# A change to a kernel

A Trainium2 kernel in raw Bass for eight cores. Each change is traced through the code before it is run; then its result is given, and at the end why.

## The inputs

From the reference program:

~~~python
D_MODEL = 1024
BATCH = 8
SEQ = 2048
DEPTH = 2
GRID_W = 64
CTX_LEN = 256
HEAD_DIM = 64
D_MIX = D_MODEL
A_WIDTH = D_MIX // 4
B_WIDTH = 3 * D_MIX // 8
C_WIDTH = D_MIX - A_WIDTH - B_WIDTH
A_BLOCKS = A_WIDTH // HEAD_DIM
B_HEADS = B_WIDTH // HEAD_DIM
C_HEADS = C_WIDTH // HEAD_DIM
CONV_W = 4
CONV_PAD_LEFT = 2
LRU_C = 8.0
GLA_RANK = 16
GLA_TAU = 16.0
CHUNK = 64
D_FF = 4 * D_MODEL
POS_BASE = 10000.0
EPS = 1e-6
SPLIT_SIZES = [A_WIDTH] * 2 + [B_WIDTH] * 4 + [GLA_RANK] + [C_WIDTH] * 4 + [C_HEADS] * 4
D_IN = sum(SPLIT_SIZES)
def setup_inputs(seed: int = 0) -> dict:
    key = jax.random.key(seed)
    ks = jax.random.split(key, 24)
    def nrm(k, shape, s):
        return s * jax.random.normal(k, shape, jnp.float32)
    x = nrm(ks[0], (BATCH, SEQ, D_MODEL), 1.0)
    c = nrm(ks[1], (BATCH, D_MODEL), 1.0)
    ctx = nrm(ks[2], (BATCH, CTX_LEN, D_MODEL), 1.0)
    c_ctx = nrm(ks[3], (D_MODEL,), 1.0)
    ada_w = nrm(ks[4], (DEPTH, D_MODEL, 6 * D_MODEL), D_MODEL ** -0.5)
    ada_b = nrm(ks[5], (DEPTH, 6 * D_MODEL), 0.01)
    norm1_g = 1.0 + nrm(ks[6], (DEPTH, D_MODEL), 0.02)
    norm2_g = 1.0 + nrm(ks[7], (DEPTH, D_MODEL), 0.02)
    w_in = nrm(ks[8], (DEPTH, D_MODEL, D_IN), D_MODEL ** -0.5)
    conv_w = nrm(ks[9], (DEPTH, CONV_W, A_WIDTH), CONV_W ** -0.5)
    conv_b = nrm(ks[10], (DEPTH, A_WIDTH), 0.01)
    lru_gate_w = nrm(ks[11], (DEPTH, 2, 2, A_BLOCKS, HEAD_DIM, HEAD_DIM), HEAD_DIM ** -0.5)
    lru_gate_b = nrm(ks[12], (DEPTH, 2, 2, A_WIDTH), 0.01)
    p = jax.random.uniform(ks[13], (DEPTH, 2, A_WIDTH), jnp.float32, 0.9, 0.999)
    lru_lambda = jnp.log(p) - jnp.log1p(-p)
    gla_w2 = nrm(ks[14], (DEPTH, 2, GLA_RANK, B_WIDTH), GLA_RANK ** -0.5)
    gla_b2 = 2.0 + nrm(ks[15], (DEPTH, 2, B_WIDTH), 0.1)
    i_bias = nrm(ks[16], (DEPTH, 2, C_HEADS), 0.1)
    f_bias = jnp.linspace(3.0, 6.0, C_HEADS, dtype=jnp.float32) + nrm(ks[17], (DEPTH, 2, C_HEADS), 0.1)
    mlstm_gate_b = jnp.stack([i_bias, f_bias], axis=2)
    head_norm_g = 1.0 + nrm(ks[18], (DEPTH, D_MIX), 0.02)
    w_out = nrm(ks[19], (DEPTH, D_MIX, D_MODEL), D_MIX ** -0.5)
    mlp_w1 = nrm(ks[20], (DEPTH, D_MODEL, D_FF), D_MODEL ** -0.5)
    mlp_w2 = nrm(ks[21], (DEPTH, D_FF, D_MODEL), D_FF ** -0.5)
    final_g = 1.0 + nrm(ks[22], (D_MODEL,), 0.02)
    return {"x": x, "c": c, "ctx": ctx, "c_ctx": c_ctx, "ada_w": ada_w, "ada_b": ada_b,
            "norm1_g": norm1_g, "norm2_g": norm2_g, "w_in": w_in, "conv_w": conv_w, "conv_b": conv_b,
            "lru_gate_w": lru_gate_w, "lru_gate_b": lru_gate_b, "lru_lambda": lru_lambda,
            "gla_w2": gla_w2, "gla_b2": gla_b2, "mlstm_gate_b": mlstm_gate_b, "head_norm_g": head_norm_g,
            "w_out": w_out, "mlp_w1": mlp_w1, "mlp_w2": mlp_w2, "final_g": final_g}
~~~

## The kernel

This version passes the check below. Parts that the changes do not touch are left out, as marked.

~~~python
import math
import numpy as np
import concourse.bass as bass
import concourse.mybir as mybir
from concourse.bass_utils import run_bass_kernel_spmd
F32 = mybir.dt.float32
BF16 = mybir.dt.bfloat16
I32 = mybir.dt.int32
AF = mybir.ActivationFunctionType
ALU = mybir.AluOpType
D = 1024
TL = 2048
TC = 256
T = TL + TC
NCH = T // 128
DEPTH = 2
# ... lines 17 to 92 left out
class Sig:
# ... lines 94 to 98 left out
    def up(self, *key):
        self.n += 1
        self.counts[key] = self.n
        return self.sem, 1
    def landed(self, *key):
        self.n += 16
        self.counts[key] = self.n
        return self.sem, 16
    def at(self, *key):
        return self.sem, (self.counts[key] if self.strict else self.counts.get(key, 0))
class Slots:
    def __init__(self):
        self.by = {}
    def swap(self, slot, sig, *key):
        old = self.by.get(slot)
        self.by[slot] = (sig, key)
# ... lines 115 to 118 left out
CHUNKS = [(0, 256, 1)] + [(256 + 512 * i, 512, 0) for i in range(4)]
GROUPS = 8
ORDERS = [list(range(NCH)), [1, 0] + list(range(NCH - 1, 1, -1))]
PASSES = [[(0, 768, [(0, 256, 1), (256, 512, 0)])] + [(t, 768, [(t, 384, 0), (t + 384, 384, 0)]) for t in (768, 1536)],
          [(t, 768, [(t, 384, 0), (t + 384, 384, 0)]) for t in (256, 1024)] + [(1792, 512, [(1792, 512, 0)])]]
# ... lines 124 to 129 stand in the diff
    nc = bass.Bass('TRN2', target_bir_lowering=False)
    def din(name, shape):
        return nc.dram_tensor(name, list(shape), F32, kind='ExternalInput').ap()
    x_d = din('x', [TL, D]); ctx_d = din('ctx', [TC, D]); cc_d = din('cc', [128, 16])
    adaw_d = din('ada_w', [DEPTH, D, 6 * D]); win_d = din('w_in', [DEPTH, D, DIN])
    wg24_d = din('wg24', [DEPTH, D, 120]); sel_d = din('sel', [128, 12 * 128]); gatew_d = din('gatew', [DEPTH, 128, 8 * 128])
    w2_d = din('gla_w2', [DEPTH, 2, 16, 384]); wout_d = din('w_out', [DEPTH, D, D])
    w1_d = din('mlp_w1', [DEPTH, D, DFF]); wm2_d = din('mlp_w2', [DEPTH, DFF, D])
    prm_d = din('prm', [DEPTH, 128, NPRM]); fg_d = din('fg', [128, D]); cst_d = din('cst', [128, NCST])
# ... lines 139 to 143 left out
    at = [base]
    size = {F32: 4, BF16: 2, I32: 4}
    def tile(name, cols, dt=F32, off=None):
        if off is None:
            off = at[0]
            at[0] = off + (cols * size[dt] + 31) // 32 * 32
        assert off + cols * size[dt] <= nc.sbuf_usable_end, (name, off)
        return nc.alloc_sbuf_tensor_at(name, [128, cols], dt, offset=off)[:, :], off
    def v3(ap, b):
        return ap.rearrange('p (a b) -> p a b', b=b)
    def sig(name):
        return Sig(nc, name, counts, strict)
    IDf, _ = tile('IDf', 128)
    CB_, _ = tile('CB', 7 * 128, BF16); CB = v3(CB_, 128)
    IDb, MASKF, MASKB, ONESb, BLK64, EAb, EBb = [CB[:, i, :] for i in range(7)]
    MASKS = [MASKF, MASKB]
    PRM_, _ = tile('PRM', DEPTH * NPRM); PRM = v3(PRM_, NPRM)
    CCT, _ = tile('CCT', 16)
    CCb_, _ = tile('CCb', 16, BF16); CCb = v3(CCb_, 2)
    MOD_, _ = tile('MOD', DEPTH * 96); MOD = MOD_.rearrange('p (l a b) -> p l a b', l=DEPTH, b=2)
    A1_, _ = tile('A1', DEPTH * 16); A1 = A1_.rearrange('p (l a b) -> p l a b', l=DEPTH, b=2)
    A2_, _ = tile('A2', DEPTH * 16); A2 = A2_.rearrange('p (l a b) -> p l a b', l=DEPTH, b=2)
    EPSC, _ = tile('EPSC', 4)
    KAP_, _ = tile('KAP', DEPTH * 8); KAP = KAP_.rearrange('p (l a b) -> p l a b', l=DEPTH, b=2)
    NB_, _ = tile('NB', DEPTH * 18); NB = v3(NB_, 18)
    SS, _ = tile('SS', 4)
    SEL_, _ = tile('SEL', 12 * 128, BF16); SEL = v3(SEL_, 128)
    Wl_, _ = tile('Wl', 8 * 16, BF16); Wl = v3(Wl_, 16)
    W2_, _ = tile('W2', 768, BF16); W2 = W2_[0:16]
    BUF = [tile('BUF%d' % i, 8 * T, BF16) for i in range(2)]
    STREAM = [v3(b[0], T) for b in BUF]
    R = at[0]
    psum = nc.alloc_psum_tensor('psum', [128, 4096], F32)
    def ps(off, n, dt=F32, np_=128):
        if dt == F32:
            return psum[0:np_, off:off + n]
        return psum[0:np_, off:off + (n + 1) // 2].bitcast(dt)[:, 0:n]
    XP = psum[:, 256:256 + T]
    def prm(l, name, i=0):
        o, _ = PC[name]
        return PRM[:, l, o + i:o + i + 1]
    at[0] = R
    H2_, h2_off = tile('H2', 8 * 768, BF16); H2 = v3(H2_, 768)
    A1X, _ = tile('A1X', 8 * 768, BF16)
    RING = [tile('RING%d' % i, 4096, BF16)[0] for i in range(NR)]
    XT1_, _ = tile('XT1', 8 * 768)
    TM = [tile('TM%d' % i, 512)[0] for i in range(2)]
    TN = [tile('TN%d' % i, 512)[0] for i in range(2)]
    RS, _ = tile('RS', 768)
    XT0_, _ = tile('XT0', 8 * 768)
    XT = [v3(XT0_, 768), v3(XT1_, 768)]
    MIXEND = at[0]
    WO_, wo_off = tile('WO', 8 * D, BF16); WO = v3(WO_, D)
    A1Y = [tile('A1Y%d' % i, 24 * 768, BF16, BUF[i][1])[0] for i in range(2)]
    LASTB = v3(tile('LASTB', 4 * T, F32, BUF[(DEPTH - 1 + 1) % 2][1])[0], T // 2)
# ... lines 199 to 204 left out
    at[0] = h2_off
    Wx = [v3(tile('Wx%d' % i, 1024, BF16)[0], 128) for i in range(2)]
    Wga = [v3(tile('Wga%d' % i, 1024, BF16)[0], 128) for i in range(2)]
# ... lines 208 to 214 stand in the diff
        t, off = tile('XC%d' % a, T); XC.append(t)
        Ha.append(tile('Ha%d' % a, T, F32, off)[0])
        t, off = tile('XCb%d' % a, T, BF16); XCb.append(t)
        SQA.append(tile('SQA%d' % a, T, BF16, off)[0])
    RA = [tile('RA%d' % d, T)[0] for d in range(2)]
    IM = [tile('IM%d' % d, T)[0] for d in range(2)]
    E2 = [tile('E2%d' % i, 512)[0] for i in range(2)]
# ... lines 222 to 227 stand in the diff
    VA_, _ = tile('VA', T, BF16); VA = v3(VA_, 128)
    VB_, _ = tile('VB', T, BF16); VB = v3(VB_, 128)
    OUT, _ = tile('OUT', T); PL, _ = tile('PL', T)
    QDs = [tile('QD%d' % i, T, BF16)[0] for i in range(2)]
    KDs = [tile('KD%d' % i, T, BF16)[0] for i in range(2)]
    KTs = [v3(tile('KT0', T, BF16, qb_off)[0], 128), v3(tile('KT1', T, BF16, kb_off)[0], 128)]
    DECs = [tile('DEC%d' % i, NCH)[0] for i in range(2)]
# ... lines 235 to 243 left out
    at[0] = R + 12544
    XL_, _ = tile('XL', 8 * T); XL = v3(XL_, T)
    RSs = [tile('RSs%d' % i, 512)[0] for i in range(2)]
    TMPs = [tile('TMP%d' % i, 512)[0] for i in range(3)]
    CST, _ = tile('CST', NCST)
    PIDX = CST[:, 896:897]; RIDX = CST[:, 897:929]; CIDX = CST[:, 929:993]
    POSR_, _ = tile('POSR', 4 * 32); POSR = v3(POSR_, 32)
    POSC_, _ = tile('POSC', 4 * 64); POSC = v3(POSC_, 64)
    FRQ, _ = tile('FRQ', 2)
    PTI, _ = tile('PTI', 64, I32); PTF, _ = tile('PTF', 64); PTA = [tile('PTA%d' % i, 64)[0] for i in range(8)]
    assert at[0] <= wo_off + 4096
    at[0] = wo_off + 4096
# ... lines 256 to 263 stand in the diff
    d_aw = [sig('d_aw%d' % i) for i in range(3)]
    d_sel = sig('d_sel'); d_w2g = sig('d_w2g'); d_wl = sig('d_wl'); d_w24 = sig('d_w24'); d_gw = sig('d_gw')
    d_wx = [sig('d_wx%d' % i) for i in range(2)]; d_wga = [sig('d_wga%d' % i) for i in range(2)]
    d_wb = {(i, n): sig('d_wb%d%s' % (i, n)) for i in range(2) for n in 'qkvg'}
    d_wo = sig('d_wo'); d_bg = [sig('d_bg%d' % i) for i in range(DEPTH)]; d_ring = [sig('d_ring%d' % i) for i in range(NR)]
    d_out = [sig('d_out%d' % i) for i in range(2)]
    pe_x = sig('pe_x'); pe_ada = sig('pe_ada'); pe_norm = sig('pe_norm'); pe_lr = sig('pe_lr')
    pe_ga = sig('pe_ga'); pe_gp = sig('pe_gp'); pe_mlp = sig('pe_mlp'); pe_fin = sig('pe_fin')
    v_load = sig('v_load'); v_ada = sig('v_ada'); v_norm = sig('v_norm'); v_lr = sig('v_lr')
    v_ga = sig('v_ga'); v_gp = sig('v_gp'); v_mlp = sig('v_mlp'); v_fin = sig('v_fin')
# ... lines 274 to 279 stand in the diff
        return a_ga if g < 2 else a_gp
    def grp_pe(g):
        return pe_ga if g < 2 else pe_gp
    def kind_of(g):
# ... lines 284 to 291 left out
    def sync_program(e):
        e.dma_start(out=CST, in_=cst_d).then_inc(*d_cst.landed())
        for l in range(DEPTH):
            e.dma_start(out=PRM[:, l, :], in_=prm_d[l]).then_inc(*d_prm.landed(l))
        e.dma_start(out=CCT, in_=cc_d).then_inc(*d_cc.landed())
        for it in range(NCH):
            if it >= 3:
                e.wait_ge(*pe_x.at(it - 3, 1))
            src = ctx_d[it * 128:(it + 1) * 128, :] if it < 2 else x_d[(it - 2) * 128:(it - 1) * 128, :]
            e.dma_start(out=ST[it % 3], in_=src).then_inc(*d_st[it % 3].landed(it))
        for c, (t0, n, _) in enumerate(CHUNKS):
# ... lines 303 to 323 left out
    def tensor_program(e):
        banks = Slots()
        def take(b, *freed):
            free(e, banks.swap(b, *freed))
        def chain(out, pairs):
            for i, (lhsT, rhs) in enumerate(pairs):
                inst = e.matmul(out, lhsT=lhsT, rhs=rhs, start=(i == 0), stop=(i == len(pairs) - 1))
            return inst
        e.wait_ge(*d_cst.at())
        e.wait_ge(*v_load.at('cb'))
        for it in range(NCH):
            e.wait_ge(*d_st[it % 3].at(it))
            for half in range(2):
                b = (it * 2 + half) % 4
                take(b, v_load, 'x', it, half)
                for q in range(4):
                    k = half * 4 + q
                    inst = e.transpose(ps(b * 512 + q * 128, 128), ST[it % 3][:, k * 128:(k + 1) * 128], IDf)
# ... lines 342 to 353 left out
        def turn():
# ... lines 355 to 357 left out
            for q in range(4):
                inst = e.transpose(ps(7 * 512 + q * 2, 2), MR[j % 2][0:2, q * 128:(q + 1) * 128], IDf[0:2, 0:2])
# ... lines 360 to 366 left out
                chain(ps(c % 4 * 512, n), [(BLK64, SQ[:, t0:t0 + n])]).then_inc(*pe.up('hn', l, g, c))
        ada(4)
        turn()
        for c, (t0, n, _) in enumerate(CHUNKS):
# ... lines 371 to 374 left out
        for l in range(DEPTH):
            HT = STREAM[l % 2]; Y = STREAM[(l + 1) % 2]
            def proj(W, M, c):
                t0, n, _ = CHUNKS[c]
                return [(W[:, k, 0:M], HT[:, k, t0:t0 + n]) for k in range(8)]
# ... lines 380 to 383 left out
                chain(ps(c % 4 * 512, n, np_=16), proj(Wl, 16, c)).then_inc(*pe_lr.up('lr', l, c))
# ... lines 385 to 400 left out
            def lru_gates(a, blocks):
                for c, (t0, n, _) in enumerate(CHUNKS):
                    e.wait_ge(*g_ga.at('xcb', l, a, c))
                    for d in range(2):
                        for w in range(2):
                            b = d * 2 + w
                            take(b, a_ga, 'sr' if w == 0 else 'si', l, a, c, d)
                            chain(ps(b * 512, n), [(GW[:, a * 4 + d * 2 + w, :], XCb[a][:, t0:t0 + n])]).then_inc(*pe_ga.up('r' if w == 0 else 'i', l, a, c, d))
# ... lines 409 to 418 left out
            if l == 0:
                ada(5)
            lru_gates(1, [0, 0, 0, 0, 0])
            if l == 0:
# ... lines 423 to 429 stand in the diff
                    b = u[0] % 4
                    u[0] += 1
                    take(b, *freed)
                    return b * 512
                wb = WB[g % 2]
                e.wait_ge(*d_wb[g % 2, 'q'].at(l, g))
                for c, (t0, n, _) in enumerate(CHUNKS):
                    b = nxt(a_gp, 'q', l, g, c)
                    chain(ps(b, n), proj(wb['q'], 128, c)).then_inc(*pe_gp.up('q', l, g, c))
                e.wait_ge(*d_wb[g % 2, 'k'].at(l, g))
                for c, (t0, n, _) in enumerate(CHUNKS):
                    b = nxt(v_gp, 'k', l, g, c)
                    chain(ps(b, n), proj(wb['k'], 128, c)).then_inc(*pe_gp.up('k', l, g, c))
                e.wait_ge(*d_wb[g % 2, 'v'].at(l, g))
                for cb in range(0, NCH, 4):
                    b = nxt(v_gp, 'v1', l, g, cb)
                    for c in range(cb, min(cb + 4, NCH)):
                        inst = chain(ps(b + (c - cb) * 128, 128), [(HT[:, k, c * 128:(c + 1) * 128], wb['v'][:, k, :]) for k in range(8)])
                    inst.then_inc(*pe_gp.up('v', l, g, cb))
# ... lines 449 to 468 left out
                for d in range(2):
                    for cb in range(0, NCH, 4):
# ... lines 471 to 475 left out
                        for c in range(cb, min(cb + 4, NCH)):
                            inst = e.transpose(ps(b, 512, BF16)[:, (c - cb) * 128:(c - cb + 1) * 128], KDs[d][:, c * 128:(c + 1) * 128], IDb)
# ... lines 478 to 485 left out
                    e.matmul(ps(2560, 128), lhsT=KDs[d][64:128, t], rhs=QDs[d][64:128, t], start=True, stop=True).then_inc(*pe_gp.up('sc', l, g, d, i))
# ... lines 487 to 494 left out
                def outputs(d, i):
# ... lines 496 to 507 left out
                    s0, s1 = SCbs[d][:, i % 2, 0:128], SCbs[d][:, i % 2, 128:256]
                    inst = chain(ps(b * 512, 128), [(Sbs[d][:, i % 2, :], QDs[d][:, t]), (VA[:, c, :], s0), (VB[:, c, :], s1)])
                    if kd == 1:
                        if i > 0:
                            e.wait_ge(*g_gp.at('nsb', l, g, d, i - 1))
                        inst = chain(ps(b * 512 + 128, 128), [(nSbs[d][:, i % 2, :], QDs[d][:, t]), (EAb, s0), (EBb, s1)])
# ... lines 514 to 531 left out
            def sums2(p):
                for s, (t0, n, _) in enumerate(passes[p][2]):
# ... lines 534 to 536 left out
                    chain(ps(s * 512, n), [(ONESb, H2[:, k, o:o + n]) for k in range(8)]).then_inc(*pe_mlp.up('s2', l, p, s))
            def after(p, f):
                if l < DEPTH - 1:
                    if f == 9:
                        for s, (t0, n, _) in enumerate(passes[p][2]):
                            e.wait_ge(*a_mlp.at('sq1', l, p, s))
                            take(4 + s, a_mlp, 'ln1', l, p, s)
                            chain(ps((4 + s) * 512, n), [(ONESb, Y[:, k, t0:t0 + n]) for k in range(8)]).then_inc(*pe_mlp.up('s1', l, p, s))
                elif f % 5 == 2 and f // 5 < passes[p][1] // 128:
                    j = f // 5
                    if j == 0:
                        e.wait_ge(*v_mlp.at('x', l, p, 7, last_n(l, p)))
                    for half in range(2):
                        b = 4 + j % 2 * 2 + half
                        take(b, a_fin if half else a_fin, 'sq', p, j)
# ... lines 552 to 558 stand in the diff
            for p, (p0, pn, subs) in enumerate(passes):
                ns = len(subs)
                for f in range(32):
                    u = f // 4
# ... lines 563 to 565 left out
                    for s, (t0, n, _) in enumerate(subs):
# ... lines 567 to 570 left out
                        chain(ps(b * 512, n), [(v3(RING[i % NR], 512)[:, k, f % 4 * 128:f % 4 * 128 + 128], H2[:, k, t0 - p0:t0 - p0 + n]) for k in range(8)]).then_inc(*pe_mlp.up('w1', l, p, f, s))
                    if p > 0:
                        after(p - 1, f)
                for q in range(4):
                    for f in range(32):
# ... lines 576 to 579 left out
                        for kt in range(2):
                            for s, (t0, n, _) in enumerate(subs):
# ... lines 582 to 586 left out
                                inst = e.matmul(ps(b * 512, n), lhsT=v3(RING[i % NR], 256)[:, f % 16, kt * 128:(kt + 1) * 128], rhs=a1t(l, f, t0 - p0, n),
# ... lines 588 to 599 left out
    def vector_program(e):
        def tt(out, in0, in1, op):
            return e.tensor_tensor(out=out, in0=in0, in1=in1, op=op)
        def ts(out, in0, s1, s2, op0, op1=None):
# ... lines 604 to 606 left out
        def stt(out, in0, sc, in1, op0, op1):
            return e.scalar_tensor_tensor(out=out, in0=in0, scalar=sc, in1=in1, op0=op0, op1=op1)
        def scan(out, d0, d1, init):
            return e.tensor_tensor_scan(out=out, data0=d0, data1=d1, initial=init, op0=ALU.mult, op1=ALU.add)
# ... lines 611 to 671 left out
                e.tensor_copy(out=MR[j % 2][0:2, :], in_=ps(6 * 512, 512, np_=2)).then_inc(*v_ada.up('row', j))
# ... lines 673 to 703 left out
        for c, (t0, n, s_) in enumerate(CHUNKS):
# ... lines 705 to 714 left out
        for l in range(DEPTH):
            HT = STREAM[l % 2]; Y = STREAM[(l + 1) % 2]
# ... lines 717 to 726 left out
                e.tensor_copy(out=LRT[:, t0:t0 + n], in_=ps(c % 4 * 512, n, np_=16)).then_inc(*v_lr.up('lr', l, c))
# ... lines 728 to 734 left out
            def conv(a):
                o, _ = PC['convw']
                e.wait_ge(*a_ga.at('id', l, a, 4))
                for c, (t0, n, _) in enumerate(CHUNKS):
                    lo, hi = (0, TC) if c == 0 else (TC, T)
# ... lines 740 to 745 left out
            def recur(a):
                for d in range(2):
# ... lines 748 to 754 left out
                    else:
                        scan(IM[1][:, 0:TC][:, ::-1], RA[1][:, 0:TC][:, ::-1], IM[1][:, 0:TC][:, ::-1], 0.0).then_inc(*v_ga.up('scanc', l, a))
                        e.wait_ge(*v_ga.at('scanc', l, a))
                        scan(IM[1][:, TC:T][:, ::-1], RA[1][:, TC:T][:, ::-1], IM[1][:, TC:T][:, ::-1], IM[1][:, 0:1]).then_inc(*v_ga.up('scan', l, a, 1))
                e.wait_ge(*v_ga.at('scan', l, a, 1))
                tt(Ha[a], IM[0], IM[1], ALU.add).then_inc(*v_ga.up('h', l, a))
# ... lines 761 to 770 left out
            head_norm(l, 0, Ha[0], Y, RSA)
            recur(1)
            head_norm(l, 1, Ha[1], Y, RSA)
            if l == 0:
                e.wait_ge(*v_ada.at('mod', 2 * NADA - 1))
# ... lines 776 to 782 stand in the diff
                    b = u[0] % 4
                    u[0] += 1
                    return b * 512
                for c, (t0, n, _) in enumerate(CHUNKS):
                    e.wait_ge(*pe_gp.at('k', l, g, c))
# ... lines 788 to 791 left out
                for cb in range(0, NCH, 4):
                    nb4 = min(4, NCH - cb)
                    e.wait_ge(*pe_gp.at('v', l, g, cb))
                    e.tensor_copy(out=V1[:, cb:cb + nb4, 0:128], in_=v3(ps(nxt(), nb4 * 128), 128)).then_inc(*v_gp.up('v1', l, g, cb))
                for d in range(2):
                    u[0] += 5
                    for c in range(NCH):
                        plc = PL[:, c * 128:(c + 1) * 128]
                        e.wait_ge(*a_gp.at('pl', l, g, d, 4))
# ... lines 801 to 826 left out
                    e.tensor_copy(out=KTs[1][:, cb:cb + nb4, :], in_=v3(ps(nxt(), nb4 * 128, BF16), 128)).then_inc(*v_gp.up('kt', l, g, cb))
                for d in range(2):
                    if kd == 1:
                        e.memset(nSbs[d], 0.0)
                    inst = e.memset(Sbs[d], 0.0)
# ... lines 832 to 861 left out
                def add(d, i):
# ... lines 863 to 958 left out
    def scalar_program(e):
        def act(out, in_, func, bias=None, scale=None):
            kw = {}
            if bias is not None:
                kw['bias'] = bias
            if scale is not None:
                kw['scale'] = scale
            return e.activation(out=out, in_=in_, func=func, **kw)
# ... lines 967 to 969 left out
        act(FRQ, FRQ, AF.Exp, scale=-math.log(10000.0) / 256.0).then_inc(*a_load.up('frq'))
# ... lines 971 to 993 left out
        for c, (t0, n, s_) in enumerate(CHUNKS):
            e.wait_ge(*v_load.at('x', (t0 + n) // 128 - 1, 1))
            for k in range(8):
                inst = act(STREAM[0][:, k, t0:t0 + n], XL[:, k, t0:t0 + n], AF.Square)
# ... lines 998 to 1001 left out
            rs = RSs[c % 2][:, 0:n]
            act(rs, ps(c % 4 * 512, n), AF.Ln, bias=EPSC[:, 0:1], scale=1.0 / D).then_inc(*a_norm.up('ln', 0, c))
# ... lines 1004 to 1010 left out
        for l in range(DEPTH):
            HT = STREAM[l % 2]; Y = STREAM[(l + 1) % 2]
# ... lines 1013 to 1019 left out
            def conv_middle(a):
                o, _ = PC['convw']
                for c, (t0, n, _) in enumerate(CHUNKS):
                    e.wait_ge(*pe_ga.at('x', l, a, c))
                    act(XC[a][:, t0:t0 + n], XP[:, t0:t0 + n], AF.Identity, bias=prm(l, 'convb', a),
                        scale=PRM[:, l, o + a * 4 + 2:o + a * 4 + 3]).then_inc(*a_ga.up('id', l, a, c))
# ... lines 1026 to 1040 left out
            def roots(a):
                def root(i):
# ... lines 1043 to 1048 left out
                    act(t, t, AF.Exp, scale=0.5).then_inc(*a_ga.up('rt', l, a, d, c))
                for i in range(10):
# ... lines 1051 to 1053 left out
                    act(RA[d][:, t0:t0 + n], RA[d][:, t0:t0 + n], AF.Exp, scale=KAP[:, l, a * 2 + d, 0:1]).then_inc(*a_ga.up('ab', l, a, d, c))
# ... lines 1055 to 1063 left out
            sigmoids(1)
            e.wait_ge(*v_ga.at('h', l, 0))
            e.wait_ge(*g_ga.at('im', l, 1, 4, 1))
            head_norm(l, 0, Ha[0], SQA[0], RSA)
# ... lines 1068 to 1074 stand in the diff
                def nxt():
# ... lines 1076 to 1082 stand in the diff
                u[0] += 10
                t1n = 0
                for d in range(2):
                    nb = NB[:, l, kd * 6 + (g - 2) % 3 * 2 + d:kd * 6 + (g - 2) % 3 * 2 + d + 1]
                    for c, (t0, n, _) in enumerate(CHUNKS):
                        t = T1s[(c + d) % 2][:, 0:n]
                        e.wait_ge(*pe_gp.at('f', l, g, d, c))
                        if c >= 2:
                            e.wait_ge(*a_gp.at('pl', l, g, d, c - 2))
                        elif d == 1:
                            e.wait_ge(*v_gp.at('kd', l, g, 0, 4))
                        act(t, ps(nxt(), n), AF.Exp, bias=nb, scale=-1.0).then_inc(*a_gp.up('sp', l, g, d, c))
                        e.wait_ge(*a_gp.at('sp', l, g, d, c))
                        if d == 1 and c == 0 and kd == 0:
                            e.wait_ge(*a_gp.at('ek', l, g, 0, 4))
                        act(PL[:, t0:t0 + n], t, AF.Ln, bias=EPSC[:, 1:2]).then_inc(*a_gp.up('pl', l, g, d, c))
                    e.wait_ge(*v_gp.at('sc', l, g, d, NCH - 1))
# ... lines 1100 to 1129 left out
                    act(KTs[0][:, cb:cb + nb4, :], v3(ps(nxt(), nb4 * 128, BF16), 128), AF.Copy).then_inc(*a_gp.up('kt', l, g, cb))
# ... lines 1131 to 1158 left out
            def squares(key, p, s, ks):
                t0, n, _ = passes[p][2][s]
                o = t0 - passes[p][0]
                for k in ks:
                    e.wait_ge(*v_mlp.at('xo' if key == '2' else 'x', l, p, k, s))
                    dst = H2[:, k, o:o + n] if key == '2' else Y[:, k, t0:t0 + n]
# ... lines 1165 to 1266 left out
    def gpsimd_program(e):
# ... lines 1268 to 1278 left out
        def group_weights(l, g):
            c0 = (512 if kind_of(g) == 0 else 2064) + (g - 2) % 3 * 128
            for i, n in enumerate('qkvg'):
                e.dma_start(out=WB[g % 2][n], in_=cols(win_d[l], c0 + 384 * i)).then_inc(*d_wb[g % 2, n].landed(l, g))
        def mlp_weights(l, us):
            for u in us:
                if u < 8:
                    e.dma_start(out=w1s_d[l, u], in_=cols(w1_d[l], u * 512, 512)).then_inc(*d_bg[l].landed(u))
                else:
                    q, h = (u - 8) // 2, (u - 8) % 2
                    e.dma_start(out=w2s_d[l, q, :, h * 16:(h + 1) * 16, :],
                                in_=wm2_d[l][h * 2048:(h + 1) * 2048, q * 256:(q + 1) * 256].rearrange('(f p) c -> p f c', p=128)).then_inc(*d_bg[l].landed(u))
# ... lines 1291 to 1327 left out
        for l in range(DEPTH):
            if l > 0:
                e.wait_ge(*pe_gp.at('hn', l - 1, GROUPS - 1, 4))
# ... lines 1331 to 1343 left out
            if l == 0:
                ada(range(19, 24))
            lru_squares(l, 0)
            lru_inputs(l, 1)
# ... lines 1348 to 1366 stand in the diff
                        e.wait_ge(*pe_gp.at('po', l, g, d, i - 1))
                    else:
                        e.wait_ge(*v_gp.at('sbz', l, g))
                    e.tensor_tensor(out=Sbs[d][:, (i + 1) % 2, :], in0=SbFs[d][:, (i + 1) % 2, 0:128], in1=BLK64, op=ALU.mult).then_inc(*g_gp.up('sb', l, g, d, i))
                def nsb(d, i):
                    c = ORDERS[d][i]
                    e.wait_ge(*v_gp.at('r', l, g, d, i))
                    if i >= 1:
                        e.wait_ge(*pe_gp.at('po', l, g, d, i - 1))
                    else:
                        e.wait_ge(*v_gp.at('sbz', l, g))
                    e.tensor_scalar(out=nSbs[d][:, (i + 1) % 2, :], in0=BLK64, scalar1=Rsts[d][:, 128:129], scalar2=DECs[d][:, c:c + 1],
                                    op0=ALU.mult, op1=ALU.mult).then_inc(*g_gp.up('nsb', l, g, d, i))
                def add(d, i):
# ... lines 1381 to 1449 left out
~~~

## The check

Each version is built for the chip and then run in the instruction-level simulator with its race detector on. The run must end, and the outputs must be finite and agree with the reference within bounds. A version can fail by a data race, a semaphore race, a deadlock, NaN or inf, wrong values, a read of memory that it has not written, or a refusal by the build. The simulator fills memory that was never written with NaN and refuses most reads of bytes that still belong to an earlier tile.

## Change 1, to the kernel above

~~~diff
--- before.py
+++ after.py
@@ -124,6 +124,13 @@
 NADA = 12
 NU = 16
 NR = 3
+NF = 15
+LAG = 8
+RING_AT = [0, 1, 2, 7]
+def tiles_of(c):
+    return [0, 1] if c == 0 else list(range(4 * c - 2, 4 * c + 2))
+def slot_of(d, t):
+    return t if d == 0 else 1 - t if t < 2 else 19 - t
 def ada_l(j):
     return j // NADA, j % NADA
 def program(counts, strict):
@@ -208,7 +215,7 @@
     GW_, _ = tile('GW', 1024, BF16); GW = v3(GW_, 128)
     W24_, _ = tile('W24', 8 * 120, BF16); W24 = v3(W24_, 120)
     LRB, _ = tile('LRB', T, BF16); LRT = LRB[0:16]
-    WB = [{n: v3(tile('WB%d%s' % (i, n), 1024, BF16)[0], 128) for n in 'qkvg'} for i in range(2)]
+    WB = [{n: v3(tile('WB%d%s' % (i, n), 1024, BF16, wo_off + (i * 4 + j) * 2048)[0], 128) for j, n in enumerate('qkvg')} for i in range(2)]
     GRP = at[0]
     XC = []; XCb = []; Ha = []; SQA = []
     for a in range(2):
@@ -222,6 +229,27 @@
     TIo = [tile('TI%d' % i, 512) for i in range(2)]
     TI = [t[0] for t in TIo]; RSA = [tile('RSA%d' % i, 512, F32, TIo[i][1])[0] for i in range(2)]
     assert at[0] <= MIXEND
+    at[0] = GRP
+    NT = NCH - 1
+    GQD = [[tile('GQD%d%d' % (i, d), T, BF16)[0] for d in range(2)] for i in range(2)]
+    GKD = [[tile('GKD%d%d' % (i, d), T, BF16)[0] for d in range(2)] for i in range(2)]
+    GV = [v3(tile('GV%d' % i, T, BF16)[0], 128) for i in range(2)]
+    GU = [tile('GU%d' % d, 64 * NCH)[0] for d in range(2)]
+    GDF = [tile('GDF%d' % d, 64 * NCH)[0] for d in range(2)]
+    GPL = [tile('GPL%d' % d, 512)[0] for d in range(2)]
+    GEN = [[tile('GEN%d%d' % (i, d), 512, BF16)[0] for d in range(2)] for i in range(2)]
+    GEP = [[tile('GEP%d%d' % (i, d), 512, BF16)[0] for d in range(2)] for i in range(2)]
+    GKT = tile('GKT', 1024, BF16)[0].rearrange('p (d t f) -> p d t f', d=2, f=128)
+    GSC = [tile('GSC%d' % i, 1024, BF16)[0].rearrange('p (h j d t) -> p h j d t', h=2, j=2, d=2) for i in range(2)]
+    GZ = [tile('GZ%d' % i, 512)[0] for i in range(2)]
+    GSQ, _ = tile('GSQ', 512, BF16)
+    GRS, _ = tile('GRS', 512)
+    RST, _ = tile('RST', 512, BF16)
+    assert at[0] <= MIXEND
+    at[0] = h2_off
+    GS = [[tile('GS%d%d' % (i, d), 64 * NCH, BF16)[0] for d in range(2)] for i in range(2)]
+    GDC = [[tile('GDC%d%d' % (i, d), NCH)[0] for d in range(2)] for i in range(2)]
+    assert at[0] <= h2_off + 12160
     at[0] = GRP
     Qb, qb_off = tile('Qb', T, BF16); Kb, kb_off = tile('Kb', T, BF16)
     V1_, _ = tile('V1', NCH * 130, BF16); V1 = v3(V1_, 130)
@@ -256,8 +284,8 @@
     ST = [tile('ST%d' % i, D)[0] for i in range(3)]
     at[0] = BUF[1][1] + 2 * T * 2
     AW = [v3(tile('AW%d' % i, 4096, BF16)[0], 512) for i in range(3)]
-    at[0] = BUF[1][1]
-    MR = [tile('MR%d' % i, 512, F32, wo_off + i * 2048)[0] for i in range(2)]
+    MROFF = [wo_off + 16384, BUF[1][1] + 33792]
+    MR = [tile('MR%d' % i, 512, F32, MROFF[i])[0] for i in range(2)]
     d_cst = sig('d_cst'); d_prm = sig('d_prm'); d_cc = sig('d_cc'); d_fg = sig('d_fg')
     d_st = [sig('d_st%d' % i) for i in range(3)]
     d_xs = sig('d_xs'); d_xt = [sig('d_xt%d' % i) for i in range(2)]; d_sp = [sig('d_sp%d' % i) for i in range(2)]
@@ -274,6 +302,8 @@
     a_load = sig('a_load'); a_ada = sig('a_ada'); a_norm = sig('a_norm'); a_lr = sig('a_lr')
     a_ga = sig('a_ga'); a_gp = sig('a_gp'); a_mlp = sig('a_mlp'); a_fin = sig('a_fin')
     g_ga = sig('g_ga'); g_gp = sig('g_gp')
+    pe_at = sig('pe_at'); v_at = sig('v_at'); a_at = sig('a_at'); g_at = sig('g_at')
+    bank = {}
     def grp_v(g):
         return v_ga if g < 2 else v_gp
     def grp_a(g):
@@ -423,7 +453,125 @@
                 ada(3, True)
             head_norm(l, 0, SQA[0])
             head_norm(l, 1, SQA[1])
-            for g in range(2, GROUPS):
+            rn = [0]
+            def item(key, *freed):
+                b = RING_AT[rn[0] % 4]
+                rn[0] += 1
+                take(b, *freed)
+                bank[key] = b * 512
+                return b * 512
+            def decays(n):
+                gi, c = divmod(n, 5)
+                t0, w, _ = CHUNKS[c]
+                if n == 0:
+                    e.wait_ge(*d_w2g.at(l))
+                    e.wait_ge(*v_lr.at('lr', l, 4))
+                for d in range(2):
+                    b = item(('f', l, n, d), a_at, 'sp', l, n, d)
+                    chain(ps(b, w), [(W2[:, d * 384 + gi * 128:d * 384 + (gi + 1) * 128], LRT[:, t0:t0 + w])]).then_inc(*pe_at.up('f', l, n, d))
+            def projected(m, n, freed):
+                gi, c = divmod(n, 5)
+                if c == 0:
+                    e.wait_ge(*d_wb[gi % 2, m].at(l, gi + 2))
+                b = item((m, l, n), *freed)
+                chain(ps(b, CHUNKS[c][1]), proj(WB[gi % 2][m], 128, c)).then_inc(*pe_at.up(m, l, n))
+            def values(n):
+                gi, c = divmod(n, 5)
+                if c == 0:
+                    e.wait_ge(*d_wb[gi % 2, 'v'].at(l, gi + 2))
+                b = item(('v', l, n), a_at, 'v', l, n)
+                for j, t in enumerate(tiles_of(c)):
+                    inst = chain(ps(b + j * 128, 128), [(HT[:, k, t * 128:(t + 1) * 128], WB[gi % 2]['v'][:, k, :]) for k in range(8)])
+                inst.then_inc(*pe_at.up('v', l, n))
+            def turned_keys(n):
+                gi, c = divmod(n, 5)
+                b = item(('kt', l, n), a_at, 'kt', l, n)
+                e.wait_ge(*v_at.at('kd', l, n))
+                for d in range(2):
+                    for j, t in enumerate(tiles_of(c)):
+                        inst = e.transpose(ps(b, 1024, BF16)[:, (d * 4 + j) * 128:(d * 4 + j + 1) * 128], GKD[gi % 2][d][:, t * 128:(t + 1) * 128], IDb)
+                inst.then_inc(*pe_at.up('kt', l, n))
+            def updates(n):
+                gi, c = divmod(n, 5)
+                ts_ = tiles_of(c)
+                b = item(('u', l, n), a_at, 'u', l, n)
+                e.wait_ge(*a_at.at('v', l, n))
+                e.wait_ge(*a_at.at('kt', l, n))
+                for d in range(2):
+                    for j, t in enumerate(ts_):
+                        o = (d * 4 + (j if d == 0 else len(ts_) - 1 - j)) * 64
+                        for h in range(2):
+                            hs = slice(h * 64, h * 64 + 64)
+                            inst = e.matmul(psum[hs, b + o:b + o + 64], lhsT=GKT[:, d, j, hs], rhs=GV[gi % 2][:, t, hs], start=True, stop=True)
+                inst.then_inc(*pe_at.up('u', l, n))
+            def scored(n, p):
+                gi, c = divmod(n, 5)
+                take(3, v_at, 'm', l, n, p)
+                take(4, v_at, 'm', l, n, p)
+                for j in range(2):
+                    t = tiles_of(c)[2 * p + j]
+                    tok = slice(t * 128, (t + 1) * 128)
+                    for d in range(2):
+                        for h in range(2):
+                            hs = slice(h * 64, h * 64 + 64)
+                            inst = e.matmul(ps((3 + h) * 512 + (j * 2 + d) * 128, 128), lhsT=GKD[gi % 2][d][hs, tok], rhs=GQD[gi % 2][d][hs, tok], start=True, stop=True)
+                inst.then_inc(*pe_at.up('sc', l, n, p))
+            def put_out(n, j):
+                gi, c = divmod(n, 5)
+                t = tiles_of(c)[j]
+                tok = slice(t * 128, (t + 1) * 128)
+                b = 5 + n % 2
+                if j == 0:
+                    take(b, v_at, 'z', l, n)
+                if c == 0 and j == 0:
+                    e.wait_ge(*v_at.at('s', l, gi, 1))
+                e.wait_ge(*v_at.at('m', l, n, j // 2))
+                for h in range(2):
+                    hs = slice(h * 64, h * 64 + 64)
+                    pairs = []
+                    for d in range(2):
+                        sl = slot_of(d, t)
+                        if sl > 0:
+                            pairs.append((v3(GS[gi % 2][d], NCH)[hs, :, sl - 1], GQD[gi % 2][d][hs, tok]))
+                        pairs.append((GV[gi % 2][:, t, hs], GSC[j // 2][:, h, j % 2, d, :]))
+                    inst = chain(psum[hs, b * 512 + j * 128:b * 512 + (j + 1) * 128], pairs)
+                inst.then_inc(*pe_at.up('o', l, n, j))
+            def normed(n):
+                w = CHUNKS[n % 5][1]
+                b = item(('hn', l, n), a_at, 'ln', l, n)
+                e.wait_ge(*a_at.at('sq', l, n))
+                chain(ps(b, w), [(BLK64, GSQ[:, 0:w])]).then_inc(*pe_at.up('hn', l, n))
+            for n in range(NF + LAG + 1):
+                on = n - LAG
+                nt = len(tiles_of(on % 5)) if 0 <= on < NF else 0
+                if n < NF:
+                    decays(n)
+                if nt:
+                    scored(on, 0)
+                if 0 <= n - 1 < NF:
+                    projected('k', n - 1, (v_at, 'kd', l, n - 1))
+                if 0 <= on - 1 < NF:
+                    normed(on - 1)
+                if nt:
+                    put_out(on, 0)
+                    put_out(on, 1)
+                if nt > 2:
+                    scored(on, 1)
+                if 0 <= n - 2 < NF:
+                    turned_keys(n - 2)
+                if 0 <= n - 1 < NF:
+                    projected('q', n - 1, (v_at, 'qd', l, n - 1))
+                if 0 <= n - 2 < NF:
+                    updates(n - 2)
+                if nt > 2:
+                    put_out(on, 2)
+                    put_out(on, 3)
+                if n % 5 == 1 and 0 <= n - 6 < NF:
+                    for m in range(n - 6, n - 1):
+                        projected('g', m, (a_at, 'g', l, m))
+                if 0 <= n - 1 < NF:
+                    values(n - 1)
+            for g in range(5, GROUPS):
                 kd = kind_of(g)
                 u = [0]
                 def nxt(*freed):
@@ -552,7 +700,7 @@
                         for q in range(4):
                             inst = e.transpose(ps(b * 512 + q * 128, 128), XT[p % 2][:, half * 4 + q, j * 128:(j + 1) * 128], IDf)
                         inst.then_inc(*pe_fin.up(p, j, half))
-            e.wait_ge(*d_wo.at(l))
+            e.wait_ge(*d_wo.at(l, 1))
             e.wait_ge(*grp_v(GROUPS - 1).at('y', l, GROUPS - 1, 4))
             out_proj(0, range(8))
             sums2(0)
@@ -776,7 +924,84 @@
                 scales(0, A2, 'n2g', 4)
                 scales(1, A1, 'n1g', 1)
                 scales(1, A2, 'n2g', 4)
-            for g in range(2, GROUPS):
+            e.wait_ge(*v_ga.at('y', l, 1, 4))
+            e.wait_ge(*pe_ga.at('hn', l, 1, 4))
+            e.memset(RST, 1.0).then_inc(*v_at.up('rst0', l))
+            e.wait_ge(*v_at.at('rst0', l))
+            e.memset(RST[:, 0:512:128], 0.0).then_inc(*v_at.up('rst', l))
+            for i in range(2):
+                for d in range(2):
+                    inst = e.memset(GDC[i][d][:, NT:NCH], 0.0)
+            inst.then_inc(*v_at.up('dz', l))
+            def running(n):
+                w = CHUNKS[n % 5][1]
+                for d in range(2):
+                    p = GPL[d][:, 0:w]
+                    if d == 1:
+                        p = p[:, ::-1]
+                    e.wait_ge(*a_at.at('pl', l, n, d))
+                    if n == 0:
+                        e.wait_ge(*v_at.at('rst', l))
+                    scan(p, RST[:, 0:w], p, 0.0).then_inc(*v_at.up('cs', l, n, d))
+            def keys(n):
+                gi, c = divmod(n, 5)
+                t0, w, _ = CHUNKS[c]
+                e.wait_ge(*pe_at.at('k', l, n))
+                if gi >= 2:
+                    e.wait_ge(*pe_at.at('o', l, n - 10, len(tiles_of(c)) - 1))
+                for d in range(2):
+                    e.wait_ge(*a_at.at('en', l, n, d))
+                    inst = tt(GKD[gi % 2][d][:, t0:t0 + w], ps(bank['k', l, n], w), GEN[n % 2][d][:, 0:w], ALU.mult)
+                inst.then_inc(*v_at.up('kd', l, n))
+            def queries(n):
+                gi, c = divmod(n, 5)
+                t0, w, _ = CHUNKS[c]
+                e.wait_ge(*pe_at.at('q', l, n))
+                for d in range(2):
+                    e.wait_ge(*a_at.at('ep', l, n, d))
+                    inst = stt(GQD[gi % 2][d][:, t0:t0 + w], ps(bank['q', l, n], w), 0.125, GEP[n % 2][d][:, 0:w], ALU.mult, ALU.mult)
+                inst.then_inc(*v_at.up('qd', l, n))
+            def masked(n, p):
+                e.wait_ge(*pe_at.at('sc', l, n, p))
+                if n > 0:
+                    e.wait_ge(*pe_at.at('o', l, n - 1, len(tiles_of((n - 1) % 5)) - 1))
+                tt(GSC[p].rearrange('p h j d t -> p (h j) d t'), ps(3 * 512, 1024).rearrange('p (a d t) -> p a d t', d=2, t=128),
+                   CB[:, 1:3, :].unsqueeze(1).broadcast_to([128, 4, 2, 128]), ALU.mult).then_inc(*v_at.up('m', l, n, p))
+            def states(gi):
+                for d in range(2):
+                    e.wait_ge(*a_at.at('u', l, 5 * gi + 4))
+                    e.wait_ge(*g_at.at('df', l, gi, d))
+                    if gi >= 2:
+                        e.wait_ge(*pe_at.at('o', l, 5 * gi - 6, 3))
+                    e.tensor_tensor_scan(out=GS[gi % 2][d], data0=GU[d], data1=GDF[d], initial=0.0, op0=ALU.add, op1=ALU.mult).then_inc(*v_at.up('s', l, gi, d))
+            def gated(n):
+                gi, c = divmod(n, 5)
+                t0, w, _ = CHUNKS[c]
+                e.wait_ge(*pe_at.at('o', l, n, len(tiles_of(c)) - 1))
+                e.wait_ge(*a_at.at('sq', l, n))
+                e.wait_ge(*a_at.at('g', l, n))
+                if n >= 2:
+                    e.wait_ge(*g_at.at('y', l, n - 2))
+                stt(GZ[n % 2][:, 0:w], ps((5 + n % 2) * 512, w), prm(l, 'hng', gi + 2), Y[:, gi + 2, t0:t0 + w], ALU.mult, ALU.mult).then_inc(*v_at.up('z', l, n))
+            for n in range(NF + LAG + 1):
+                on = n - LAG
+                nt = len(tiles_of(on % 5)) if 0 <= on < NF else 0
+                if nt:
+                    masked(on, 0)
+                if 0 <= on - 1 < NF:
+                    gated(on - 1)
+                if n < NF:
+                    running(n)
+                if 0 <= n - 1 < NF:
+                    keys(n - 1)
+                if nt > 2:
+                    masked(on, 1)
+                if 0 <= n - 1 < NF:
+                    queries(n - 1)
+                if n % 5 == 1 and 0 <= n - 6 < NF:
+                    states((n - 6) // 5)
+            e.wait_ge(*g_at.at('y', l, NF - 1))
+            for g in range(5, GROUPS):
                 kd = kind_of(g)
                 u = [5]
                 def nxt():
@@ -1068,7 +1293,110 @@
             roots(1)
             e.wait_ge(*v_ga.at('h', l, 1))
             head_norm(l, 1, Ha[1], SQA[1], RSA)
-            for g in range(2, GROUPS):
+            e.wait_ge(*v_ga.at('y', l, 1, 4))
+            def value_copy(n):
+                gi, c = divmod(n, 5)
+                ts_ = tiles_of(c)
+                e.wait_ge(*pe_at.at('v', l, n))
+                if gi >= 2:
+                    e.wait_ge(*pe_at.at('o', l, n - 10, len(ts_) - 1))
+                act(GV[gi % 2][:, ts_[0]:ts_[-1] + 1, :], v3(ps(bank['v', l, n], len(ts_) * 128), 128), AF.Copy).then_inc(*a_at.up('v', l, n))
+            def softplus(n):
+                gi, c = divmod(n, 5)
+                w = CHUNKS[c][1]
+                for d in range(2):
+                    p = GPL[d][:, 0:w]
+                    e.wait_ge(*pe_at.at('f', l, n, d))
+                    if n >= 1:
+                        e.wait_ge(*a_at.at('dc', l, n - 1))
+                    act(p, ps(bank['f', l, n, d], w), AF.Exp, bias=NB[:, l, gi * 2 + d:gi * 2 + d + 1], scale=-1.0).then_inc(*a_at.up('sp', l, n, d))
+                for d in range(2):
+                    p = GPL[d][:, 0:w]
+                    e.wait_ge(*a_at.at('sp', l, n, d))
+                    act(p, p, AF.Ln, bias=EPSC[:, 1:2]).then_inc(*a_at.up('pl', l, n, d))
+            def exponentials(n):
+                gi, c = divmod(n, 5)
+                w = CHUNKS[c][1]
+                ts_ = tiles_of(c)
+                for d in range(2):
+                    e.wait_ge(*v_at.at('cs', l, n, d))
+                    if n >= 2:
+                        e.wait_ge(*v_at.at('kd', l, n - 2))
+                    act(GEN[n % 2][d][:, 0:w], GPL[d][:, 0:w], AF.Exp, scale=1.0 / 16.0).then_inc(*a_at.up('en', l, n, d))
+                for d in range(2):
+                    if n >= 2:
+                        e.wait_ge(*v_at.at('qd', l, n - 2))
+                    act(GEP[n % 2][d][:, 0:w], GPL[d][:, 0:w], AF.Exp, scale=-1.0 / 16.0).then_inc(*a_at.up('ep', l, n, d))
+                for d in range(2):
+                    ends = v3(GPL[d][:, 0:w], 128)[:, :, 127 if d == 0 else 0]
+                    lo, hi = ts_[0], ts_[-1] + 1
+                    if d == 0:
+                        m = min(hi, NT)
+                        src, dst = ends[:, 0:m - lo], GDC[gi % 2][0][:, lo:m]
+                    else:
+                        s0, s1 = slot_of(1, hi - 1), min(slot_of(1, lo) + 1, NT)
+                        src, dst = ends[:, ::-1][:, 0:s1 - s0], GDC[gi % 2][1][:, s0:s1]
+                    if c == 0 and gi >= 2:
+                        e.wait_ge(*g_at.at('df', l, gi - 2, d))
+                    inst = act(dst, src, AF.Exp, scale=-1.0 / 16.0)
+                inst.then_inc(*a_at.up('dc', l, n))
+            def key_copy(n):
+                ts_ = tiles_of(n % 5)
+                e.wait_ge(*pe_at.at('kt', l, n))
+                if n >= 1:
+                    e.wait_ge(*pe_at.at('u', l, n - 1))
+                nt = len(ts_)
+                src = ps(bank['kt', l, n], 1024, BF16).rearrange('p (d t f) -> p d t f', d=2, f=128)
+                act(GKT[:, :, 0:nt, :], src[:, :, 0:nt, :], AF.Copy).then_inc(*a_at.up('kt', l, n))
+            def update_copy(n):
+                gi, c = divmod(n, 5)
+                ts_ = tiles_of(c)
+                nt = len(ts_)
+                e.wait_ge(*pe_at.at('u', l, n))
+                for d in range(2):
+                    s0 = min(slot_of(d, t) for t in ts_)
+                    if c == 0 and gi >= 1:
+                        e.wait_ge(*v_at.at('s', l, gi - 1, d))
+                    inst = act(v3(GU[d], NCH).rearrange('p f s -> p s f')[:, s0:s0 + nt, :], v3(ps(bank['u', l, n] + d * 256, nt * 64), 64), AF.Copy)
+                inst.then_inc(*a_at.up('u', l, n))
+            def squared(n):
+                w = CHUNKS[n % 5][1]
+                e.wait_ge(*pe_at.at('o', l, n, len(tiles_of(n % 5)) - 1))
+                if n >= 1:
+                    e.wait_ge(*pe_at.at('hn', l, n - 1))
+                act(GSQ[:, 0:w], ps((5 + n % 2) * 512, w), AF.Square).then_inc(*a_at.up('sq', l, n))
+            def factored(n):
+                w = CHUNKS[n % 5][1]
+                r = GRS[:, 0:w]
+                e.wait_ge(*pe_at.at('hn', l, n))
+                if n >= 1:
+                    e.wait_ge(*g_at.at('y', l, n - 1))
+                act(r, ps(bank['hn', l, n], w), AF.Ln, bias=EPSC[:, 0:1], scale=1.0 / 64).then_inc(*a_at.up('ln', l, n))
+                e.wait_ge(*a_at.at('ln', l, n))
+                act(r, r, AF.Exp, scale=-0.5).then_inc(*a_at.up('rs', l, n))
+            for n in range(NF + LAG + 1):
+                on = n - LAG
+                if 0 <= n - 2 < NF:
+                    value_copy(n - 2)
+                if n < NF:
+                    softplus(n)
+                if 0 <= on - 1 < NF:
+                    factored(on - 1)
+                if 0 <= n - 2 < NF:
+                    key_copy(n - 2)
+                if n < NF:
+                    exponentials(n)
+                if 0 <= n - 2 < NF:
+                    update_copy(n - 2)
+                if 0 <= on < NF:
+                    squared(on)
+                if n % 5 == 1 and 0 <= n - 6 < NF:
+                    for m in range(n - 6, n - 1):
+                        gi, c = divmod(m, 5)
+                        t0, w, _ = CHUNKS[c]
+                        e.wait_ge(*pe_at.at('g', l, m))
+                        act(Y[:, gi + 2, t0:t0 + w], ps(bank['g', l, m], w), AF.Silu).then_inc(*a_at.up('g', l, m))
+            for g in range(5, GROUPS):
                 kd = kind_of(g)
                 sc_ = 1.0 / 16.0 if kd == 0 else 1.0
                 u = [0]
@@ -1076,7 +1404,7 @@
                     b = u[0] % 4
                     u[0] += 1
                     return b * 512
-                e.wait_ge(*grp_v(g - 1).at('y', l, g - 1, 4))
+                e.wait_ge(*(g_at.at('y', l, NF - 1) if g == 5 else v_gp.at('y', l, g - 1, 4)))
                 for c, (t0, n, _) in enumerate(CHUNKS):
                     e.wait_ge(*pe_gp.at('q', l, g, c))
                     act(Qb[:, t0:t0 + n], ps(nxt(), n), AF.Copy, scale=0.125).then_inc(*a_gp.up('q', l, g, c))
@@ -1348,19 +1676,44 @@
             lru_squares(l, 1)
             if l == 0:
                 e.wait_ge(*v_ada.at('mod', 2 * NADA - 1))
-            e.dma_start(out=WO, in_=wout_d[l].rearrange('(g p) c -> p g c', p=128)).then_inc(*d_wo.landed(l))
             mlp_weights(l, range(4))
-            for g in range(2, GROUPS):
+            Y = STREAM[(l + 1) % 2]
+            for n in range(NF + LAG + 1):
+                on = n - LAG
+                if n % 5 == 0 and n < NF:
+                    mlp_weights(l, range(4 + n // 5 * 2, 6 + n // 5 * 2))
+                if 0 <= on - 1 < NF:
+                    gi, c = divmod(on - 1, 5)
+                    t0, w, _ = CHUNKS[c]
+                    e.wait_ge(*v_at.at('z', l, on - 1))
+                    e.wait_ge(*a_at.at('rs', l, on - 1))
+                    e.tensor_tensor(out=Y[:, gi + 2, t0:t0 + w], in0=GZ[(on - 1) % 2][:, 0:w], in1=GRS[:, 0:w], op=ALU.mult).then_inc(*g_at.up('y', l, on - 1))
+                if n % 5 == 0 and 0 <= n - 5 < NF:
+                    gi = (n - 5) // 5
+                    for d in range(2):
+                        e.wait_ge(*a_at.at('dc', l, n - 1))
+                        if gi == 0:
+                            e.wait_ge(*v_at.at('dz', l))
+                        else:
+                            e.wait_ge(*v_at.at('s', l, gi - 1, d))
+                        e.tensor_copy(out=v3(GDF[d], NCH), in_=GDC[gi % 2][d].unsqueeze(1).broadcast_to([128, 64, NCH])).then_inc(*g_at.up('df', l, gi, d))
+                if n % 5 == 1 and 0 <= n - 6 < NF:
+                    e.wait_ge(*pe_at.at('g', l, n - 2))
+                    group_weights(l, (n - 6) // 5 + 4)
+            for g in range(5, GROUPS):
                 kd = kind_of(g)
                 mlp_weights(l, range(2 * g, 2 * g + 2))
-                e.wait_ge(*grp_v(g - 1).at('y', l, g - 1, 4))
+                e.wait_ge(*(g_at.at('y', l, NF - 1) if g == 5 else v_gp.at('y', l, g - 1, 4)))
                 e.wait_ge(*v_gp.at('v1', l, g, 16))
                 e.tensor_copy(out=VA[:, :, 0:64], in_=V1[:, :, 0:64])
                 e.tensor_copy(out=VB[:, :, 64:128], in_=V1[:, :, 64:128]).then_inc(*g_gp.up('vb', l, g))
                 e.memset(OUT, 0.0).then_inc(*g_gp.up('oz', l, g))
+                e.wait_ge(*pe_gp.at('g', l, g, 4))
                 if g + 2 < GROUPS:
-                    e.wait_ge(*pe_gp.at('g', l, g, 4))
                     group_weights(l, g + 2)
+                else:
+                    half = slice((g % 2) * 4, (g % 2) * 4 + 4)
+                    e.dma_start(out=WO[:, half, :], in_=wout_d[l].rearrange('(g p) c -> p g c', p=128)[:, half, :]).then_inc(*d_wo.landed(l, g % 2))
                 def sb(d, i):
                     e.wait_ge(*a_gp.at('sbf', l, g, d, i))
                     if i >= 1:
~~~

### Trace

1. Hunks in order.
 - Constants `NF = 15`, `LAG = 8`, `RING_AT`, `tiles_of`, `slot_of`.
 - `WB` moves to `wo_off + (i * 4 + j) * 2048`.
 - New G* tiles go at `GRP`, with `GS`/`GDC` at `h2_off`.
 - `MR` moves to `wo_off + 16384` and `BUF[1]` + 33792.
 - Semaphores `pe_at`, `v_at`, `a_at`, `g_at` and the dict `bank` are added.
 - PE, Vector, Scalar and GpSimd get a pipeline for groups 2..4 over 15 chunks. PSUM: ring 0, 1, 2, 7; scores 3, 4; outputs 5, 6.
 - The old loop starts at 5.
 - `WO` loads in two halves, and `out_proj` waits on `d_wo.at(l, 1)`.

2. Space at `GRP`. Wx 4096, Wga 4096, GW 2048, W24 1920 and LRB 4608 put `GRP` at R + 16768. GQD 18432, GKD 18432, GV, GU and GDF 27648, five 4096 sets (GPL, GEN, GEP, GSC, GZ) 20480, GKT 2048, GSQ 1024, GRS 2048 and RST 1024 total 91136, so the end is R + 107904. MIXEND is R + 12288·2 + 24576·3 + 4096·2 + 3072 = R + 109568. The assert holds by 1664 bytes. GS 9216 plus GDC 4·96 ends at 9600, below 12160 and below W24 at 10240, so W24 and LRB survive. `MR[0]` adds 2048 bytes past WO; the base and NPRM are left out, so that total cannot be formed.

3. Does `GDC` over GW, or `GS` over Wx, meet a live reader? Vector first waits `pe_ga.at('hn', l, 1, 4)`, which follows the gate matmuls; TensorE matmuls complete in program order. Scalar enters after `v_ga.at('y', l, 1, 4)`, the last lru head norm. GPL overlays lru buffers already consumed by then.

4. WB over WO, ST and MR. At l = 0, ST ends at wo_off + 16384, where the new MR[0] begins; AW ends at 9216 + 24576 = 33792, where MR[1] begins. The loads of groups 2 and 3 are in left-out lines. The old WB (from R + 16768) lay on XL, A1X and RING, so its loads had to follow XL's readers, which come after the ST transposes, and the last A1X matmuls, which come after `out_proj`. Later loads: at n = 6, `pe_at.at('g', l, 4)` covers group 2's q, k and v, issued earlier on PE, and group 4 goes to WB[0]. At n = 11 group 5 goes to WB[1], at n = 16 group 6 to WB[0], and g = 5 loads 7.

5. WO halves: 4·1024·2 = 8192 bytes. Half 0 is exactly WB[0], written in g = 6 after `pe_gp.at('g', l, g, 4)`; half 1 is WB[1], in g = 7. Both share `d_wo`. Can a partial count pass? `at(l, 1)` is 32 for l = 0, reachable only when both DMAs have posted everything. The Trainium skill's DMA page says intermediate values prove nothing, and only the full sum is used here.

6. The ring without `hn`: f0 f1 k kt q u v, bank reused four items later. f0(n) waits for kt(n-3), f1 for q(n-2), k for u(n-3), all drained in iteration n-1. kt waits for v(n-2), first on Scalar in iteration n; q and u wait for `sp` of n; v waits for `kd`(n-1). With `hn`: hn waits for v(n-2), and v waits for `ln`(on-1), placed after `softplus`. At n = 6 the five g items wait for kd, kt, qd, u, then the first silu; Scalar reaches that silu after work PE has already issued. No cycle.

7. A middle trip, n = 13 (on = 5). PE: decays(13), scored(5,0), k(12), hn(4), put_out(5,0), (5,1), kt(11), q(12), u(11), v(12). Chunk 5 has c = 0, so one pair. put_out needs `s`(1,1), issued by Vector at n = 11 after `u`(9), `df`(1). `df`(1) is at GpSimd n = 10, after `dc`(9) and `s`(0). In a four-tile trip, masked(on,1) sits behind running(n), which needs only `pl`(n). Scalar's key_copy needs kt, behind scored(on,1), which needs only m(on,0). Last trip n = 23: hn(14), z(14), rs(14), y(14) all occur.

8. Buffer reuse.
 - GPL: `dc`(n-1), in order on ScalarE after en and ep.
 - GEN/GEP: `kd`/`qd`(n-2). GKD, GV: o(n-10). GQD follows keys on the same engine.
 - GKT: `u`(n-1). GU and GDF: `s`(gi-1,d). GS: o(4,3) for gi = 2. GDC: `df`(gi-2).
 - GSC: o(n-1). GZ: y(n-2). GRS: y(n-1). GSQ: hn(n-1).
 - PSUM 5/6: freed by `z`, which itself waits `sq`, so both readers are covered.

9. Arithmetic. The state scan is (state + u)·decay with column 17 zero, so each of 64 rows restarts. Backward slots: tile 1→0, 0→1, 17→2, 2→17; chunk 1 writes decays for slots 14..16 from tiles 5, 4, 3. Updates place tile 5 first, s0 = 14, which agrees. RST zeros at 0, 128, 256, 384 restart both directions, and the ends 127 and 0 match. Score columns (3+h)·512 + (j·2+d)·128 match `(h j) d t`. Scaling by 0.125, hng index gi + 2 and 1/64 match.

10. Do the put_out chains break PSUM rules? GS uses 64 rows and GV 128, into one bank. Within a chain, consecutive matmuls share rows, so they are not disjoint row tiles; the GS tiles of h = 0 and h = 1 write `psum[hs, ...]`, partitions 0-63 and 64-127, which are different quadrants. Each `start` clears bits only over its quadrants; earlier columns are finished sums and keep their data. Score halves h = 0 and h = 1, which are disjoint row tiles, go to banks 3 and 4. `masked` has one PSUM input. The GpSimd additions touch only SBUF.

11. Could the old loop starting at 5 lose an initialisation? Only VA's 0:64 and VB's 64:128 are written in the printed lines; their other halves, and the extra V1 columns, are set in left-out lines. If such a line were tied to g = 2 it would no longer run, but nothing printed shows that. Printed `grp_v(g - 1)` waits were replaced by `g_at.at('y', l, NF - 1)` on Scalar and GpSimd, and Vector has the same wait. y(14) follows put_out(14), so the overlay of Qb on GQD is safe.

12. Does `bank` exist when read? tensor_program is defined first and fills it; the order of calls is left out. GS is a bf16 scan output and RST a bf16 scan input; the Trainium skill states fp32 compute inside VectorE and forbids neither.

13. Weighing: no fault is found on the printed lines. The riskiest new access is the WO half over WB, closed by `e.wait_ge(*pe_gp.at('g', l, g, 4))`. Residual risk is in left-out lines: group-2 initialisation, early WB waits and the space total. The forecast is a pass.

Verdict before the run: it passes the check (chance of passing: 69 in 100).

### Result

The version passed the check. It also gave the right result on a Trainium2 chip.

## Why change 1 passed

A near version failed with a data race:

~~~text
PsumBankConflict: PSUM bank conflict (core 0): PE WRITE(psum) and the earlier PE WRITE(psum) both use PSUM bank 3, partitions 0-31, and nothing orders them: the earlier instruction is PE instruction #1245 and engine PE is only synchronized with PE instructions through #1202. PSUM collision: two Tensor Engine matmuls from different row tiles (stationary operands at SBUF partitions 0 and 64, tiling mode 64x128) write the same PSUM bank quadrant (partitions 0-127 and 0-127) without ordering. The PE array runs different row tiles of one tiling mode concurrently; on trn2 this is NRT error 1004 (PSUM_COLLISION) at 4 or more fp32 columns per matmul and silently wrong sums at 1-2 columns.
[cut]
~~~

From that version to this one (the hunks that bear on the fault; 5 others are left out):

~~~diff
--- before.py
+++ after.py
@@ -505,14 +505,16 @@
                             inst = e.matmul(psum[hs, b + o:b + o + 64], lhsT=GKT[:, d, j, hs], rhs=GV[gi % 2][:, t, hs], start=True, stop=True)
                 inst.then_inc(*pe_at.up('u', l, n))
-            def scored(n, j):
+            def scored(n, p):
                 gi, c = divmod(n, 5)
-                t = tiles_of(c)[j]
-                tok = slice(t * 128, (t + 1) * 128)
-                take(3 + j % 2, v_at, 'm', l, n, j)
-                for d in range(2):
-                    for h in range(2):
-                        hs = slice(h * 64, h * 64 + 64)
-                        inst = e.matmul(ps((3 + j % 2) * 512 + (d * 2 + h) * 128, 128), lhsT=GKD[gi % 2][d][hs, tok], rhs=GQD[gi % 2][d][hs, tok], start=True, stop=True)
-                inst.then_inc(*pe_at.up('sc', l, n, j))
+                take(3, v_at, 'm', l, n, p)
+                take(4, v_at, 'm', l, n, p)
+                for j in range(2):
+                    t = tiles_of(c)[2 * p + j]
+                    tok = slice(t * 128, (t + 1) * 128)
+                    for d in range(2):
+                        for h in range(2):
+                            hs = slice(h * 64, h * 64 + 64)
+                            inst = e.matmul(ps((3 + h) * 512 + (j * 2 + d) * 128, 128), lhsT=GKD[gi % 2][d][hs, tok], rhs=GQD[gi % 2][d][hs, tok], start=True, stop=True)
+                inst.then_inc(*pe_at.up('sc', l, n, p))
             def put_out(n, j):
                 gi, c = divmod(n, 5)
@@ -532,5 +534,5 @@
                         if sl > 0:
                             pairs.append((v3(GS[gi % 2][d], NCH)[hs, :, sl - 1], GQD[gi % 2][d][hs, tok]))
-                        pairs.append((GV[gi % 2][:, t, hs], GSC[j % 3][:, (d * 2 + h) * 128:(d * 2 + h + 1) * 128]))
+                        pairs.append((GV[gi % 2][:, t, hs], GSC[j // 2][:, h, j % 2, d, :]))
                     inst = chain(psum[hs, b * 512 + j * 128:b * 512 + (j + 1) * 128], pairs)
                 inst.then_inc(*pe_at.up('o', l, n, j))
@@ -964,13 +962,10 @@
                     inst = stt(GQD[gi % 2][d][:, t0:t0 + w], ps(bank['q', l, n], w), 0.125, GEP[n % 2][d][:, 0:w], ALU.mult, ALU.mult)
                 inst.then_inc(*v_at.up('qd', l, n))
-            def masked(n, j):
-                e.wait_ge(*pe_at.at('sc', l, n, j))
-                i = j % 3
-                if j == 3:
-                    e.wait_ge(*pe_at.at('o', l, n, 0))
-                elif n > 0:
+            def masked(n, p):
+                e.wait_ge(*pe_at.at('sc', l, n, p))
+                if n > 0:
                     e.wait_ge(*pe_at.at('o', l, n - 1, len(tiles_of((n - 1) % 5)) - 1))
-                tt(GSC[i].rearrange('p (d h t) -> p d h t', d=2, h=2), ps((3 + j % 2) * 512, 512).rearrange('p (d h t) -> p d h t', d=2, h=2),
-                   CB[:, 1:3, :].unsqueeze(2).broadcast_to([128, 2, 2, 128]), ALU.mult).then_inc(*v_at.up('m', l, n, j))
+                tt(GSC[p].rearrange('p h j d t -> p (h j) d t'), ps(3 * 512, 1024).rearrange('p (a d t) -> p a d t', d=2, t=128),
+                   CB[:, 1:3, :].unsqueeze(1).broadcast_to([128, 4, 2, 128]), ALU.mult).then_inc(*v_at.up('m', l, n, p))
             def states(gi):
                 for d in range(2):
~~~

The easiest place to break is `scored`. Each score matmul contracts over 64 rows, `GKD[gi % 2][d][hs, tok]`, starting at SBUF partition 0 for h = 0 and 64 for h = 1. Each writes all 128 output partitions, and no wait stands between the two.

The near version wrote both halves to `(3 + j % 2) * 512 + (d * 2 + h) * 128`: one bank, different columns. Its message names PE writes in bank 3, stationary operands at partitions 0 and 64, and mode 64x128. The message gives no source line, but in the printed lines only `scored` at even j writes bank 3 over all 128 partitions from 64-row operands at both starts.

The deciding rule is in the message and the Trainium skill's PSUM page: different row tiles of one tiling mode may not write one bank quadrant unordered, and disjoint columns do not help. TensorE program order is not enough across row tiles.

Here `ps((3 + h) * 512 + (j * 2 + d) * 128, 128)` gives each row tile its own bank, with four matmuls in each. Two `take` calls make both banks wait for `m`. `masked` reads 1024 columns as `(h j) d t`, matching h·512 + j·256 + d·128, and `GSC[j // 2][:, h, j % 2, d, :]` reads them back.

In `put_out`, the two 64-row GS tiles are safe for another reason: their outputs go to `psum[hs, ...]`, partitions 0-63 and 64-127, which are different quadrants.

The trace in hindsight. Step 10 decided it: "Score halves h = 0 and h = 1, which are disjoint row tiles, go to banks 3 and 4", the rule the near version broke. Step 13, however, named the WO half over WB as the riskiest access and not this one. Recounted: the group tiles take 91136 bytes, ending at R + 107904, which is 1664 below MIXEND.

Step 4 (early WB loads), step 11 (the unwritten halves of VA and VB, V1's extra columns), step 12 (call order) and the space total in step 2 rested on left-out lines. The build and the simulator pass settle these for the check. On the chip, the reported correct result shows only that its run came out right.

To carry over. When matmuls of one tiling mode contracting over partitions 0-63 and 64-127 are packed into shared PSUM with no wait or explicit drain between them, check that the two row tiles write different banks or different quadrants; disjoint columns and TensorE program order do not protect them.
